# A change to a kernel

A Trainium2 kernel in raw Bass. Each change is traced through the code before it is run; then its result is given, and at the end why.

## The inputs

From the reference program:

~~~python
D_MODEL = 1024
BATCH = 1
SEQ = 2048
DEPTH = 1
PLE_DIM = 256
HG_HEADS = 8
HG_KEY = 128
HG_VAL = 128
HG_KWIDTH = HG_HEADS * HG_KEY
HG_WIDTH = HG_HEADS * HG_VAL
HG_CHUNK = 64
S5_GROUP = 16
S5_WIDTH = 512
S5_GROUPS = S5_WIDTH // S5_GROUP
S5_STATE = 64
DT_MIN = 0.001
DT_MAX = 0.1
NORM_EPS = 1e-6
IN_SIZES = (HG_KWIDTH, HG_KWIDTH, HG_WIDTH, HG_WIDTH, S5_WIDTH, S5_WIDTH, D_MODEL, D_MODEL)
IN_COLS = HG_KWIDTH * 2 + HG_WIDTH * 2 + S5_WIDTH * 2 + D_MODEL * 2
kernel_name = "hybrid_hgrn2_s5_gated_block"
_drawn_inputs = setup_inputs
def setup_inputs(seed: int = 0) -> dict:
    key = jax.random.key(seed)
    ks = jax.random.split(key, 24)
    n = lambda k, shape, scale: jax.random.normal(k, shape, jnp.float32) * scale
    L, G, N, C = DEPTH, S5_GROUPS, S5_STATE, S5_GROUP
    a_im_base = jnp.pi * jnp.arange(N, dtype=jnp.float32)
    return {
        "x": n(ks[0], (BATCH, SEQ, D_MODEL), 1.0),
        "p": n(ks[1], (DEPTH, BATCH, SEQ, PLE_DIM), 1.0),
        "norm_g": 1.0 + n(ks[2], (L, D_MODEL), 0.02),
        "w_in": n(ks[3], (L, D_MODEL, IN_COLS), D_MODEL ** -0.5),
        "hg_lb": n(ks[4], (DEPTH + 1, HG_KWIDTH), 0.1),
        "hg_norm_g": 1.0 + n(ks[5], (L, HG_WIDTH), 0.02),
        "w_o_hg": n(ks[6], (L, HG_WIDTH, D_MODEL), HG_WIDTH ** -0.5),
        "s5_a_re": -0.5 + n(ks[7], (L, G, N), 0.01),
        "s5_a_im": a_im_base[None, None, :] + n(ks[8], (L, G, N), 0.01),
        "s5_log_dt": jax.random.uniform(ks[9], (L, G), jnp.float32, math.log(DT_MIN), math.log(DT_MAX)),
        "s5_b_re": n(ks[10], (L, G, N, C), (2.0 * C) ** -0.5),
        "s5_b_im": n(ks[11], (L, G, N, C), (2.0 * C) ** -0.5),
        "s5_c_re": n(ks[12], (L, G, C, N), N ** -0.5),
        "s5_c_im": n(ks[13], (L, G, C, N), N ** -0.5),
        "s5_d": n(ks[14], (L, G, C), 1.0),
        "w_glu": n(ks[15], (L, S5_WIDTH, 2 * S5_WIDTH), S5_WIDTH ** -0.5),
        "b_glu": n(ks[16], (L, 2 * S5_WIDTH), 0.01),
        "w_o_s5": n(ks[17], (L, S5_WIDTH, D_MODEL), S5_WIDTH ** -0.5),
        "w_out": n(ks[18], (L, D_MODEL, D_MODEL), D_MODEL ** -0.5),
        "ple_norm_g": 1.0 + n(ks[19], (L, D_MODEL), 0.02),
        "w_ple": n(ks[20], (L, PLE_DIM, D_MODEL), PLE_DIM ** -0.5),
        "w_ple_gate": n(ks[21], (L, D_MODEL, D_MODEL), D_MODEL ** -0.5),
        "final_norm_g": 1.0 + n(ks[22], (D_MODEL,), 0.02),
    }
def setup_inputs(seed=0):
    import zlib
    import numpy as np
    out = dict(_drawn_inputs(seed))
    spreads = {}
    factors = {'norm_g': 4.389,
     'hg_norm_g': 60.724,
     's5_a_re': 64.0,
     's5_a_im': 52.616,
     's5_log_dt': 53.472,
     's5_b_re': 64.0,
     's5_b_im': 64.0,
     's5_c_re': 64.0,
     's5_c_im': 64.0,
     'b_glu': 168.24,
     'ple_norm_g': 200.0,
     'final_norm_g': 22.472,
     'p': 3.542,
     'w_ple': 3.544,
     'w_ple_gate': 5.042}
    for name, (base, spread) in spreads.items():
        noise = np.random.default_rng([zlib.crc32(name.encode()), seed]).standard_normal(out[name].shape)
        drawn = base * np.exp(spread * noise) if base else spread * noise
        out[name] = __import__('jax').numpy.asarray(drawn.astype(out[name].dtype))
    for name, factor in factors.items():
        out[name] = (out[name] * factor).astype(out[name].dtype)
    return out
~~~

## The kernel

This version passes the check below. Parts that the changes do not touch are left out, as marked.

~~~python
from contextlib import ExitStack
import concourse.bass as bass
from concourse import mybir
F32 = mybir.dt.float32
F32R = mybir.dt.float32r
U32 = mybir.dt.uint32
ALU = mybir.AluOpType
ACT = mybir.ActivationFunctionType
ds = bass.ds
P = 128
SEQ = 2048
D = 1024
KT = D // P
TT = 512
NT = SEQ // TT
HEADS = 8
CH = 64
NCH = TT // CH
NPAIR = TT // P
# ... lines 20 to 25 left out
GC = 16
NS = 64
SC = 8
NCK = SEQ // SC
# ... lines 30 to 43 left out
    def sb(self, name, shape, dt=F32):
        return self.stack.enter_context(self.nc.sbuf_tensor(f"{self.tag}_{name}", shape, dt))
    def ps(self, name, shape=(P, TT)):
        return self.stack.enter_context(self.nc.psum_tensor(f"{self.tag}_{name}", list(shape), F32))
    def sem(self, name):
        s = self.stack.enter_context(self.nc.semaphore(f"{self.tag}_{name}"))
        self.nums.append(s.num)
        return s
# ... lines 52 to 68 left out
    for half, src in enumerate(blocks):
# ... lines 70 to 74 left out
    for half in range(2):
        sp.wait_ge(c["prefetched"][half], 16 * number + 16)
        sp.sem_inc(raw_in[half], 16)
def phase_norm_in(nc, c, a, u_hi, u_lo):
    FIRST = 4
    with Bufs(nc, "n0") as m:
# ... lines 81 to 83 left out
        u = m.sb("u", [P, 4, TT])
        lb2 = m.sb("lb2", [P, 2, HEADS])
        lbm = m.sb("lbm", [P, HEADS])
        lbs = m.sb("lbs", [P, HEADS])
        ms = m.ps("ms", (P, NT, TT))
        first_in, x_in = [m.sem(f"first_in{i}") for i in range(FIRST)], [m.sem(f"x_in{i}") for i in range(1, NT)]
        small_in = m.sem("small_in")
        sq_done, ms_done, ln_done, rstd_done = (m.sem(n) for n in ("sq", "ms", "ln", "rstd"))
        u_done, hi_done, lo_done = (m.sem(n) for n in ("u", "hi", "lo"))
        ones_done, lb_done, lbe_done = m.sem("ones"), m.sem("lb"), m.sem("lbe")
        mk = m.sem("masks")
        block = m.block()
        @block.sync
        def _(sp):
            for i in range(FIRST):
                ks = slice(i * KT // FIRST, (i + 1) * KT // FIRST)
                sp.dma_start(xs[:, 0, ks], a["x"][:, ks, 0:TT]).then_inc(first_in[i], 16)
            for dst, src in ((c["norm_g"][:], a["norm_g"]), (c["ple_g"][:], a["ple_norm_g"]),
                             (c["fin_g"][:], a["final_norm_g"]), (c["hg_g"][:], a["hg_norm_g"]),
                             (c["b_glu"][:], a["b_glu"]), (lb2[:], a["hg_lb"])):
                sp.dma_start(dst, src).then_inc(small_in, 16)
            for t in range(1, NT):
                if t >= 3:
                    sp.wait_ge(u_done, KT * (t - 2))
                sp.dma_start(xs[:, t % 3], a["x"][:, :, t * TT:(t + 1) * TT]).then_inc(x_in[t - 1], 16)
            prefetch(sp, c, [a["w_in"][FB], a["w_in"][GB]])
        @block.gpsimd
        def _(pool):
            pool.memset(c["ones"][:], 1.0).then_inc(ones_done, 1)
            pool.memset(c["ident"][:], 0.0).then_inc(mk, 1)
            pool.memset(c["causal"][:], 1.0).then_inc(mk, 1)
            pool.memset(c["restart"][:], 1.0).then_inc(mk, 1)
            pool.wait_ge(mk, 3)
            pool.affine_select(out=c["ident"][:], in_=c["ident"][:], compare_op=ALU.not_equal, fill=1.0,
                               base=0, pattern=[[-1, P]], channel_multiplier=1).then_inc(mk, 1)
# ... lines 119 to 126 stand in the diff
            for n in range(NT * KT):
                t, k = n // KT, n % KT
                pe.wait_ge(sq_done, n + 1)
                pe.matmul(ms[:, t], c["ones"][:], sq[:, n % 2], start=k == 0, stop=k == KT - 1).then_inc(ms_done, 1)
        @block.scalar
        def _(act):
            def square(n):
                t, k = n // KT, n % KT
                if t == 0 and k % (KT // FIRST) == 0:
                    act.wait_ge(first_in[k // (KT // FIRST)], 16)
                elif k == 0:
                    act.wait_ge(x_in[t - 1], 16)
                if n >= 2:
                    act.wait_ge(ms_done, n - 1)
                act.activation(sq[:, n % 2], xs[:, t % 3, k], ACT.Square).then_inc(sq_done, 1)
            def one_over_rms(t):
                act.wait_ge(ms_done, KT * (t + 1))
                if t >= 2:
                    act.wait_ge(u_done, KT * (t - 1))
                act.activation(rstd[:, t % 2], ms[:, t], ACT.Ln, scale=1.0 / D, bias=c["eps"][:]).then_inc(ln_done, 1)
                act.wait_ge(ln_done, t + 1)
                act.activation(rstd[:, t % 2], rstd[:, t % 2], ACT.Exp, scale=-0.5).then_inc(rstd_done, 1)
            for k in range(KT):
                square(k)
            act.preload_act_table_set("natural_log_exp_and_others")
            act.wait_ge(lb_done, 1)
            one_over_rms(0)
            act.wait_ge(lb_done, 3)
            act.activation(lb2[:], lb2[:], ACT.Exp).then_inc(lbe_done, 1)
            for t in range(NT):
                for k in range(KT):
                    n = t * KT + k
                    act.wait_ge(u_done, n + 1)
                    act.activation(u_hi[:, k, t * TT:(t + 1) * TT], u[:, n % 4], ACT.Copy).then_inc(hi_done, 1)
                    if t + 1 < NT and k < KT // 2:
# ... lines 162 to 166 left out
        def _(dve):
            def split_lo(n):
                t, k = n // KT, n % KT
                dve.wait_ge(hi_done, n + 1)
                at = slice(t * TT, (t + 1) * TT)
                dve.tensor_tensor(u_lo[:, k, at], u[:, n % 4], u_hi[:, k, at].bitcast(F32), ALU.subtract).then_inc(lo_done, 1)
            dve.memset(c["eps"][:], EPS).then_inc(lb_done, 1)
            dve.wait_ge(small_in, 16 * 6)
            dve.tensor_tensor(lbm[:], lb2[:, 0], lb2[:, 1], ALU.max).then_inc(lb_done, 1)
            dve.wait_ge(lb_done, 2)
            dve.tensor_tensor(lb2[:], lb2[:], lbm[:].rearrange("p (a h) -> p a h", a=1).to_broadcast([P, 2, HEADS]),
                              ALU.subtract).then_inc(lb_done, 1)
            for t in range(NT):
                dve.wait_ge(rstd_done, t + 1)
                for k in range(KT):
                    n = t * KT + k
                    if n >= 4:
                        dve.wait_ge(lo_done, n - 3)
                    dve.scalar_tensor_tensor(u[:, n % 4], xs[:, t % 3, k], c["norm_g"][:, k:k + 1], rstd[:, t % 2],
                                             ALU.mult, ALU.mult).then_inc(u_done, 1)
                    if n >= 2:
                        split_lo(n - 2)
                if t == 0:
                    dve.wait_ge(lbe_done, 1)
                    dve.tensor_tensor(lbs[:], lb2[:, 0], lb2[:, 1], ALU.add).then_inc(lb_done, 1)
                    dve.wait_ge(lb_done, 4)
                    dve.reciprocal(lbs[:], lbs[:]).then_inc(lb_done, 1)
                    dve.wait_ge(lb_done, 5)
                    dve.tensor_tensor(c["lb"][:], lb2[:, 0], lbs[:], ALU.mult).then_inc(lb_done, 1)
                    dve.wait_ge(lb_done, 6)
                    dve.tensor_scalar(c["omlb"][:], c["lb"][:], -1.0, 1.0, ALU.mult, ALU.add).then_inc(lb_done, 1)
                    dve.tensor_scalar(c["nomlb"][:], c["lb"][:], 1.0, None, ALU.subtract).then_inc(lb_done, 1)
            split_lo(NT * KT - 2)
            split_lo(NT * KT - 1)
def phase_hgrn(nc, c, a, u_hi, u_lo):
    STEPS = HEADS * NT
    KIND = [FB, GB, IB, QB]
    with Bufs(nc, "hg") as m:
        raw = c["raw"]
        w_hi = m.sb("w_hi", [P, 4, KT, P], F32R)
        w_lo = m.sb("w_lo", [P, 4, KT, P], F32R)
# ... lines 208 to 215 stand in the diff
        ivn = m.sb("ivn", [P, NPAIR, P])
        sT = m.sb("sT", [P, NPAIR, P])
        osq = m.sb("osq", [P, TT])
# ... lines 219 to 225 stand in the diff
        pf, pg, pi, pq = (m.ps(n) for n in ("pf", "pg", "pi", "pq"))
        pk, pv, psc, po = (m.ps(n) for n in ("pk", "pv", "psc", "po"))
        raw_in = [m.sem(f"raw_in{i}") for i in range(2)]
        w_hi_done, w_lo_done, proj_done = m.sem("w_hi"), m.sem("w_lo"), m.sem("proj")
        turned, kv_done, o_done, ms_done = (m.sem(n) for n in ("turned", "kv", "o", "ms"))
        sigf, sigg, iv_done, lf_done = (m.sem(n) for n in ("sigf", "sigg", "ivc", "lfd"))
        coef_done, e2_done, e1_done = m.sem("coefd"), m.sem("e2"), m.sem("e1")
        ivn_done, osq_done, ln_done, rstd_done = (m.sem(n) for n in ("ivn", "osqd", "ln", "rstdd"))
# ... lines 234 to 239 stand in the diff
        block = m.block()
        def heads(engine, head):
            head(0, True, False)
            with engine.Fori(1, HEADS - 1) as h:
                head(h, False, False)
            head(HEADS - 1, False, True)
        @block.sync
        def _(sp):
            def head(h, first, last):
                for kind in range(2 if first else 0, 4):
                    sp.wait_ge(w_lo_done, h * 4 + kind - 1)
                    sp.dma_start(raw[:, kind % 2], a["w_in"][ds(h + KIND[kind], 1)].rearrange("a p k c -> (a p) k c")
                                 ).then_inc(raw_in[kind % 2], 16)
            prefetched(sp, c, 0, raw_in)
            heads(sp, head)
            sp.wait_ge(w_lo_done, HEADS * 4)
            prefetch(sp, c, [a["w_in"][UB], a["w_in"][UB + 1]])
            sp.wait_ge(y_done, STEPS)
            sp.dma_start(a["o_gated"][HEADS - 1, :, (NT - 1) * TT:], y[:]).then_inc(last_out, 16)
            sp.wait_ge(last_out, 16)
        @block.gpsimd
        def _(pool):
            def head(h, first, last):
                for t in range(NT - 1 if last else NT):
                    pool.wait_ge(y_done, h * NT + t + 1)
                    pool.dma_start(a["o_gated"][ds(h, 1), :, t * TT:(t + 1) * TT].rearrange("a p n -> (a p) n"),
                                   y[:]).then_inc(o_out, 16)
            pool.memset(sT[:], 0.0).then_inc(zeroed, 1)
            heads(pool, head)
            pool.wait_ge(o_out, 16 * STEPS - 16)
        @block.tensor
        def _(pe):
            def project(n, t, kind, new_weights):
                if new_weights:
                    pe.wait_ge(w_lo_done, n + kind + 1)
                out = (pf, pg, pi, pq)[kind]
                at = slice(t * TT, (t + 1) * TT)
                for k in range(KT):
                    ins = split_matmuls(pe, out[:], w_hi[:, kind, k], w_lo[:, kind, k], u_hi[:, k, at], u_lo[:, k, at],
# ... lines 279 to 319 stand in the diff
                pe.matmul(psc[:], ones_r[:], osq_lo[:], start=False, stop=True).then_inc(ms_done, 1)
            def head(h, first, last):
                for t in range(NT):
                    n = h * NT + t
                    recur = not (first and t == 0)
                    if recur:
                        pe.wait_ge(sigf, n)
                    project(n, t, 0, t == 0)
                    if recur:
                        turn(n - 1, first and t == 1)
                        pe.wait_ge(sg_done, n)
                    project(n, t, 1, t == 0)
                    if recur:
                        outer(n - 1)
                    project(n, t, 2, t == 0)
                    if recur:
                        attend(n - 1, first and t == 1)
                    project(n, t, 3, t == 0)
                    if recur:
                        mean_square(n - 1)
            heads(pe, head)
            turn(STEPS - 1, False)
            outer(STEPS - 1)
            attend(STEPS - 1, False)
            mean_square(STEPS - 1)
        @block.scalar
        def _(act):
            def round_weights(h, kind):
                act.wait_ge(raw_in[kind % 2], (h * 2 + kind // 2 + 1) * 16)
                act.activation(w_hi[:, kind], raw[:, kind % 2], ACT.Copy).then_inc(w_hi_done, 1)
            def turned_iv(s):
                act.wait_ge(turned, s * 3 * NPAIR + 2 * NPAIR)
                act.activation(ivn[:].rearrange("p a n -> p (a n)"), pv[:], ACT.Copy).then_inc(ivn_done, 1)
            def norm(s, first):
                act.wait_ge(o_done, (s + 1) * NPAIR)
                if not first:
                    act.wait_ge(yn_done, s)
                act.activation(osq[:], po[:], ACT.Square).then_inc(osq_done, 1)
# ... lines 358 to 360 left out
                act.activation(osq[:], psc[:], ACT.Ln, scale=1.0 / P, bias=c["eps"][:]).then_inc(ln_done, 1)
                act.wait_ge(ln_done, s + 1)
                act.activation(osq[:], osq[:], ACT.Exp, scale=-0.5).then_inc(rstd_done, 1)
            def head(h, first, last):
                for t in range(NT):
# ... lines 366 to 369 left out
                    if recur:
                        act.wait_ge(ke_done, n)
                    act.activation(sig[:], pf[:], ACT.Sigmoid).then_inc(sigf, 1)
                    if split:
                        round_weights(h + 1, 0)
                    if recur:
                        turned_iv(n - 1)
                    act.wait_ge(proj_done, n * 4 + 2)
                    if not first or t >= 2:
                        act.wait_ge(y_done, n - 1)
                    act.activation(sg[:, t % 2], pg[:], ACT.Sigmoid).then_inc(sigg, 1)
                    act.preload_act_table_set("natural_log_exp_and_others")
                    act.wait_ge(lfin_done, n + 1)
                    act.activation(lf[:], lf[:], ACT.Ln).then_inc(lf_done, 1)
                    if split:
                        round_weights(h + 1, 1)
                    act.wait_ge(arg_done, n + 1)
                    act.activation(coef[:], coef[:], ACT.Exp).then_inc(coef_done, 1)
                    act.wait_ge(d_done, n + 1)
                    act.activation(b[:], lf[:], ACT.Exp, scale=-1.0).then_inc(e2_done, 1)
                    act.activation(lf[:], lf[:], ACT.Exp).then_inc(e1_done, 1)
                    act.wait_ge(proj_done, n * 4 + 3)
                    act.activation(iv[:], pi[:], ACT.Copy).then_inc(iv_done, 1)
                    if split:
                        round_weights(h + 1, 2)
                    if recur:
                        norm(n - 1, first and t == 1)
                    if split:
                        act.wait_ge(proj_done, n * 4 + 4)
                        round_weights(h + 1, 3)
            act.activation(ones_r[:], c["ones"][:], ACT.Copy).then_inc(ones_done, 1)
            for kind in range(4):
                round_weights(0, kind)
            heads(act, head)
            turned_iv(STEPS - 1)
            norm(STEPS - 1, False)
        @block.vector
        def _(dve):
# ... lines 408 to 413 stand in the diff
                dve.tensor_tensor(w_lo[:, kind], raw[:, kind % 2], w_hi[:, kind].bitcast(F32),
                                  ALU.subtract).then_inc(w_lo_done, 1)
            def turned_scores(s):
                dve.wait_ge(turned, (s + 1) * 3 * NPAIR)
                dve.tensor_copy(ken[:].rearrange("p a n -> p (a n)"), pk[:]).then_inc(ken_done, 1)
# ... lines 419 to 438 stand in the diff
            def gate(s, h, t):
                dve.wait_ge(rstd_done, s + 1)
                if not (isinstance(s, int) and s == 0):
                    dve.wait_ge(o_out, s * 16)
                dve.scalar_tensor_tensor(y[:], po[:], c["hg_g"][:, ds(h, 1)], osq[:], ALU.mult, ALU.mult).then_inc(yn_done, 1)
                dve.wait_ge(yn_done, s + 1)
                dve.tensor_tensor(y[:], y[:], sg[:, t % 2], ALU.mult).then_inc(y_done, 1)
            def head(h, first, last):
                for t in range(NT):
                    n = h * NT + t
                    recur = not (first and t == 0)
                    split = t == NT - 1 and not last
                    if recur:
                        dve.wait_ge(qe_done, n)
                    dve.wait_ge(sigf, n + 1)
                    dve.tensor_scalar(lf[:], sig[:], c["omlb"][:, ds(h, 1)], c["lb"][:, ds(h, 1)], ALU.mult,
                                      ALU.add).then_inc(lfin_done, 1)
                    if split:
                        split_weights(h + 1, 0)
                    if recur:
                        turned_scores(n - 1)
                        carry_state(n - 1, t == 1)
                    dve.wait_ge(sigg, n + 1)
                    dve.tensor_tensor(sg[:, t % 2], pg[:], sg[:, t % 2], ALU.mult).then_inc(sg_done, 1)
                    dve.wait_ge(lf_done, n + 1)
                    dve.tensor_tensor_scan(b[:], c["restart"][:], lf[:], 0.0, ALU.mult, ALU.add).then_inc(scan_done, 1)
                    if split:
                        split_weights(h + 1, 1)
                    dve.wait_ge(scan_done, n + 1)
                    dve.wait_ge(r_done, 2 * n + 1)
                    dve.tensor_tensor(col(R[:, 1:NCH + 1]), ends, mids, ALU.subtract).then_inc(r_done, 1)
                    dve.wait_ge(r_done, 2 * n + 2)
                    dve.tensor_tensor(col(coef[:]), col(R[:, 0:NCH]), mids, ALU.add).then_inc(arg_done, 1)
                    dve.tensor_tensor(chunks(lf), chunks(b), mids.to_broadcast([P, NCH, CH]), ALU.subtract).then_inc(d_done, 1)
# ... lines 473 to 486 stand in the diff
                        split_weights(h + 1, 3)
            for kind in range(4):
                split_weights(0, kind)
            dve.memset(R[:], 0.0).then_inc(r_done, 1)
            dve.wait_ge(zeroed, 1)
            heads(dve, head)
            turned_scores(STEPS - 1)
            carry_state(STEPS - 1, False)
            split_square(STEPS - 1)
            gate(STEPS - 1, HEADS - 1, NT - 1)
def phase_s5(nc, c, a, u_hi, u_lo):
    NB, U_BLOCKS, Z_BLOCKS = 24, S5KT, 2 * S5KT
    NL = 2 * SC + 1
    NW = NCK // NT
    with Bufs(nc, "s5") as m:
        raw = c["raw"]
        w_hi = m.sb("w_hi", [P, 2, KT, P], F32R)
        w_lo = m.sb("w_lo", [P, 2, KT, P], F32R)
        stage = m.sb("stage", [P, NT, TT])
        are, aim, dt = m.sb("are", [P, PAIRS]), m.sb("aim", [P, PAIRS]), m.sb("dt", [P, PAIRS])
        bre, bim = m.sb("bre", [P, PAIRS, GC]), m.sb("bim", [P, PAIRS, GC])
        cre, cim = m.sb("cre", [P, PAIRS, GC]), m.sb("cim", [P, PAIRS, GC])
        dd = m.sb("dd", [GC, 2, PAIRS])
        kk = m.sb("kk", [P, NL])
        nn = m.sb("nn", [P, NCK])
        adt, turns = m.sb("adt", [P, PAIRS]), m.sb("turns", [P, PAIRS])
        mag, tn = m.sb("mag", [P, PAIRS, NL]), m.sb("tn", [P, PAIRS, NL])
        lr, li = m.sb("lr", [P, PAIRS, NL]), m.sb("li", [P, PAIRS, NL])
        den, nr = m.sb("den", [P, PAIRS]), m.sb("nr", [P, PAIRS])
        sr, si, st = m.sb("sr", [P, PAIRS]), m.sb("si", [P, PAIRS]), m.sb("st", [P, PAIRS])
        rho = m.sb("rho", [P, PAIRS])
        f_hi, f_lo = m.sb("f_hi", [P, PAIRS]), m.sb("f_lo", [P, PAIRS])
        bb = m.sb("bb", [P, 2, GC])
        X = m.sb("X", [P, 2, SC, GC])
        Z = m.sb("Z", [P, 2, SC + 1, GC])
        mt = m.sb("mt", [P, SC + 1, GC])
        w_in_t = m.sb("w_in_t", [P, 2, P])
        msb = m.sb("msb", [GC, 2, SC, GC])
# ... lines 525 to 532 left out
        py = [m.ps(f"py{q}") for q in range(2)]
# ... lines 534 to 537 left out
        sig_done, staged, stored = m.sem("sig"), m.sem("staged"), m.pool_dma_sem("stored")
# ... lines 539 to 541 left out
        xz_done, turned_done, msb_done, intra_in = m.sem("xz"), m.sem("turned"), m.sem("msb_d"), m.sem("intra_in")
# ... lines 543 to 558 left out
        def _(sp):
            def load_weights(b, r):
                sp.dma_start(raw[:, r], a["w_in"][ds(b + UB, 1)].rearrange("a p k c -> (a p) k c")).then_inc(raw_in[r], 16)
            def load_u(p, r):
                for q in range(2):
                    src = a["us"][ds(p * 2 + q, 1)].rearrange("a c j n -> (a j) c n")
                    sp.dma_start(U[:, r, q], src).then_inc(u_in[r], 16)
            def body(b, p, r, first, last):
# ... lines 567 to 579 left out
                for j in range(SC):
                    rows = slice(j * GC, (j + 1) * GC)
                    sp.dma_start(w_intra[rows, r, :, j * GC:P], msb[:, :, 0:SC - j].rearrange("c q j d -> c q (j d)")
                                 ).then_inc(intra_in, 16)
            prefetched(sp, c, 1, raw_in)
            for dst, src in ((are[:], a["s5_a_re"]), (aim[:], a["s5_a_im"]), (bre[:], a["s5_b_re"]), (bim[:], a["s5_b_im"]),
                             (cre[:], a["s5_c_re"]), (cim[:], a["s5_c_im"]), (dd[:], a["s5_d"]),
                             (dt[0:NS], a["s5_log_dt"][0:1].to_broadcast([NS, PAIRS])),
                             (dt[NS:P], a["s5_log_dt"][1:2].to_broadcast([NS, PAIRS]))):
# ... lines 589 to 597 left out
        def _(pool):
# ... lines 599 to 607 left out
            def store_y(p, r):
                pool.wait_ge(gelu_done, p + 1)
                for q in range(2):
                    dst = a["ys"][ds(p * 2 + q, 1)].rearrange("a c j n -> (a j) c n")
                    pool.dma_start(dst, ysb[:, r, q]).then_inc(ys_out[r], 16)
            def body(b, p, r, first, last):
                if p is not None and not first:
                    store_y(p - 1, 1 - r)
                for t in range(NT):
# ... lines 617 to 620 left out
                    else:
                        out = a["silu_z"][b - U_BLOCKS:b - U_BLOCKS + 1] if p is None else a["gates"][ds(p, 1)]
# ... lines 623 to 630 left out
        def _(pe):
            def project(b, r, t, first, ks=range(KT)):
                if not first and ks[0] == 0:
                    pe.wait_ge(staged, (b - 1) * NT + t + 1)
                at = slice(t * TT, (t + 1) * TT)
                for k in ks:
                    ins = split_matmuls(pe, ps[t][:], w_hi[:, r, k], w_lo[:, r, k], u_hi[:, k, at], u_lo[:, k, at],
                                        k == 0, k == KT - 1)
                if ks[-1] == KT - 1:
                    ins.then_inc(proj_done, 1)
            def body(b, p, r, first, last):
# ... lines 642 to 645 left out
                if p is not None:
# ... lines 647 to 649 left out
                    for q in range(2):
                        pe.transpose(px[:, q * P:(q + 1) * P], X[:, q].rearrange("p j c -> p (j c)"), c["ident"][:])
                    for q in range(2):
                        rows = slice(q * NS, (q + 1) * NS)
                        for k in range(2):
                            ins = pe.matmul(py[q][0:GC, NCK:NCK + P], bb[rows, k],
                                            Z[rows, k, 0:SC].rearrange("p j c -> p (j c)"), start=k == 0, stop=k == 1)
                    ins.then_inc(mats_done, 1)
                project(b, r, 1, head, range(3, KT))
                project(b, r, 2, head, range(0, 2))
                if p is not None:
# ... lines 661 to 664 left out
                    for k in range(2):
                        for q in range(2):
                            ins = pe.matmul(pin[q * NS:(q + 1) * NS, k * NCK:(k + 1) * NCK], w_in_t[:, k, q * NS:(q + 1) * NS],
                                            U[:, r, q], start=True, stop=True)
                    ins.then_inc(pin_done, 1)
                project(b, r, 2, head, range(2, KT))
                project(b, r, 3, head)
                if p is not None:
# ... lines 673 to 676 left out
                    for k in range(2):
                        for q in range(2):
                            rows = slice(q * NS, (q + 1) * NS)
                            ins = pe.matmul(py[q][:, 0:NCK], Z[rows, k, 1:SC + 1].rearrange("p j c -> p (j c)"),
                                            Hp[rows, k], start=False, stop=k == 1)
                    ins.then_inc(y_done, 1)
            slots(pe, body)
        @block.scalar
        def _(act):
            n_par = [0]
            def par(ins):
                n_par[0] += 1
                ins.then_inc(par_act, 1)
# ... lines 690 to 692 left out
            def gelu(p, r):
# ... lines 694 to 696 left out
                for q in range(2):
                    ins = act.activation(ysb[:, r, q], py[q][:, 0:NCK], ACT.Gelu_apprx_tanh)
                ins.then_inc(gelu_done, 1)
# ... lines 700 to 732 left out
        def _(dve):
            def split_weights(b, r):
                dve.wait_ge(w_hi_done, b + 1)
                dve.tensor_tensor(w_lo[:, r], raw[:, r], w_hi[:, r].bitcast(F32), ALU.subtract).then_inc(w_lo_done, 1)
            n_par = [0]
            def par(ins):
                n_par[0] += 1
                ins.then_inc(par_dve, 1)
                dve.wait_ge(par_dve, n_par[0])
            def parameters():
                bk = lambda x: x[:].rearrange("p (a b) -> p a b", b=1).to_broadcast([P, PAIRS, NL])
                bn = kk[:].rearrange("p (a b) -> p a b", a=1).to_broadcast([P, PAIRS, NL])
# ... lines 745 to 751 left out
                par(dve.tensor_scalar(li[:], tn[:], MAGIC, MAGIC, ALU.add, ALU.subtract))
                par(dve.tensor_tensor(tn[:], tn[:], li[:], ALU.subtract))
                par(dve.tensor_scalar(lr[:], tn[:], 0.25, None, ALU.add))
                par(dve.tensor_scalar(li[:], lr[:], MAGIC, MAGIC, ALU.add, ALU.subtract))
                dve.tensor_tensor(lr[:], lr[:], li[:], ALU.subtract).then_inc(chain, 1)
                dve.wait_ge(chain, 1)
                par(dve.tensor_copy(li[:], tn[:]))
                par(dve.tensor_scalar(f_hi[:], at(tn, SC), 192.0, 192.0, ALU.add, ALU.subtract))
                par(dve.tensor_tensor(f_lo[:], at(tn, SC), f_hi[:], ALU.subtract))
# ... lines 761 to 766 left out
                par(dve.tensor_tensor(den[:], den[:], st[:], ALU.add))
                par(dve.reciprocal(den[:], den[:]))
                par(dve.tensor_scalar(nr[:], at(lr, 1), 1.0, None, ALU.subtract))
                par(dve.tensor_tensor(sr[:], nr[:], are[:], ALU.mult))
                par(dve.tensor_tensor(st[:], at(li, 1), aim[:], ALU.mult))
                par(dve.tensor_tensor(sr[:], sr[:], st[:], ALU.add))
# ... lines 773 to 775 left out
                par(dve.tensor_tensor(si[:], si[:], st[:], ALU.subtract))
                par(dve.tensor_tensor(si[:], si[:], den[:], ALU.mult))
            LINKS = 38
            def pair(p, r, first):
                n = [0]
                def link(ins):
                    n[0] += 1
                    ins.then_inc(chain, 1)
                    dve.wait_ge(chain, p * LINKS + (n[0] + 1))
                pc = ds(p, 1)
                power = lambda x, j0, nj: x[:, pc, j0:j0 + nj].rearrange("p a j -> p j a").to_broadcast([P, nj, GC])
                chan = lambda x, nj: x.to_broadcast([P, nj, GC])
                sin, cos = trig[:, 0], trig[:, 1]
                def matrices():
# ... lines 790 to 793 left out
                    link(dve.scalar_tensor_tensor(bb[:, 0], flat(bre), sr[:, pc], mt[:, 0], ALU.mult, ALU.subtract))
                    link(dve.tensor_scalar(mt[:, 0], flat(bim), sr[:, pc], None, ALU.mult))
                    link(dve.scalar_tensor_tensor(bb[:, 1], flat(bre), si[:, pc], mt[:, 0], ALU.mult, ALU.add))
# ... lines 797 to 799 left out
                    link(dve.tensor_tensor(X[:, 0], X[:, 0], mt[:, 0:SC], ALU.subtract))
                    link(dve.tensor_tensor(X[:, 1], power(lr, rev, SC), chan(bb[:, 1:2], SC), ALU.mult))
                    link(dve.tensor_tensor(mt[:, 0:SC], power(li, rev, SC), chan(bb[:, 0:1], SC), ALU.mult))
                    link(dve.tensor_tensor(X[:, 1], X[:, 1], mt[:, 0:SC], ALU.add))
                    link(dve.tensor_tensor(Z[:, 0], power(lr, 0, SC + 1), chan(cre[:, pc], SC + 1), ALU.mult))
                    link(dve.tensor_tensor(mt[:], power(li, 0, SC + 1), chan(cim[:, pc], SC + 1), ALU.mult))
                    link(dve.tensor_tensor(Z[:, 0], Z[:, 0], mt[:], ALU.subtract))
                    link(dve.tensor_tensor(Z[:, 1], power(lr, 0, SC + 1), chan(cim[:, pc], SC + 1), ALU.mult))
                    link(dve.tensor_tensor(mt[:], power(li, 0, SC + 1), chan(cre[:, pc], SC + 1), ALU.mult))
                    link(dve.scalar_tensor_tensor(Z[:, 1].rearrange("p j c -> p (j c)"), Z[:, 1].rearrange("p j c -> p (j c)"),
                                                  -1.0, mt[:].rearrange("p j c -> p (j c)"), ALU.mult, ALU.subtract))
                    dve.sem_inc(xz_done, 1)
                def angles():
                    link(dve.tensor_scalar(t1[:], nn[:], f_hi[:, pc], None, ALU.mult))
                    link(dve.tensor_scalar(t2[:], t1[:], MAGIC, MAGIC, ALU.add, ALU.subtract))
                    link(dve.tensor_tensor(t1[:], t1[:], t2[:], ALU.subtract))
                    link(dve.scalar_tensor_tensor(t1[:], nn[:], f_lo[:, pc], t1[:], ALU.mult, ALU.add))
                    link(dve.tensor_scalar(t2[:], t1[:], MAGIC, MAGIC, ALU.add, ALU.subtract))
                    link(dve.tensor_tensor(sin, t1[:], t2[:], ALU.subtract))
                    link(dve.tensor_scalar(t1[:], sin, 0.25, None, ALU.add))
                    link(dve.tensor_scalar(t2[:], t1[:], MAGIC, MAGIC, ALU.add, ALU.subtract))
                    dve.tensor_tensor(cos, t1[:], t2[:], ALU.subtract).then_inc(ang_done, 1)
                def taps():
# ... lines 823 to 825 left out
                    for q in range(2):
                        src = py[q][0:GC, NCK:NCK + P]
                        dve.tensor_copy(msb[:, q, 1:SC].rearrange("c j d -> c (j d)"), src[:, GC:P])
                        dve.scalar_tensor_tensor(msb[:, q, 0], c["ident"][0:GC, 0:GC], dd[:, q, pc], src[:, 0:GC],
                                                 ALU.mult, ALU.add).then_inc(msb_done, 1)
                def states():
# ... lines 832 to 836 left out
                    link(dve.tensor_tensor(xt[:, 0], xt[:, 0], t1[:], ALU.add))
                    link(dve.tensor_tensor(xt[:, 1], im, cos, ALU.mult))
                    link(dve.tensor_tensor(t2[:], re, sin, ALU.mult))
                    link(dve.tensor_tensor(xt[:, 1], xt[:, 1], t2[:], ALU.subtract))
                    for k in range(2):
                        link(dve.tensor_tensor_scan(xt[:, k], rho[:, pc].to_broadcast([P, NCK]), xt[:, k], 0.0, ALU.mult, ALU.add))
# ... lines 843 to 845 left out
                    link(dve.tensor_tensor(Hp[:, 0, 1:], Hp[:, 0, 1:], t1[:, 0:last], ALU.subtract))
                    link(dve.tensor_tensor(Hp[:, 1, 1:], xt[:, 0, 0:last], sin[:, 0:last], ALU.mult))
                    link(dve.tensor_tensor(t2[:, 0:last], xt[:, 1, 0:last], cos[:, 0:last], ALU.mult))
                    link(dve.tensor_tensor(Hp[:, 1, 1:], Hp[:, 1, 1:], t2[:, 0:last], ALU.add))
                    assert n[0] == LINKS
                    dve.sem_inc(hp_done, 1)
                return matrices, angles, taps, states
            def body(b, p, r, first, last):
                if p is not None:
                    matrices, angles, taps, states = pair(p, r, first)
# ... lines 856 to 866 left out
                if p is not None:
                    taps()
                    states()
# ... lines 870 to 876 left out
def phase_tail(nc, c, a):
# ... lines 878 to 887 left out
    with Bufs(nc, "t") as m:
# ... lines 889 to 916 left out
        r_set, r_hi_done, r_done = m.sem("r_set"), m.sem("r_hi"), m.sem("r_done")
# ... lines 918 to 944 left out
        def following(sec, body, t, i, by):
# ... lines 946 to 950 left out
            both = seq + nxt
            return both[at + by] if at + by < len(both) else None
# ... lines 953 to 971 left out
        def y_source(k, t):
            return a["ys"].rearrange("(k g) c j n -> k (g c) j n", k=S5KT)[k, :, :, ds(t * (TT // SC), TT // SC)]
        @block.sync
        def _(sp):
# ... lines 976 to 980 left out
            def load_ein(sec, i, t_data):
                src, js = {"glu": (a["silu_z"], [i]), "os5": (a["gates"][KT:2 * KT], [2 * i, 2 * i + 1]),
                           "ohg": (a["gates"][0:KT], [i])}.get(sec, (None, []))
                for j in js:
# ... lines 985 to 989 left out
                    sp.dma_start(ein[:, quarter], src[j, :, ds(t_data * TT, TT)]).then_inc(ein_in[quarter], 16)
# ... lines 991 to 1026 left out
        def _(pool):
            def load_xa(n, half, what, k, t):
# ... lines 1029 to 1032 left out
                elif what == "o":
                    src = a["o_gated"][k, :, ds(t * TT, TT)]
                else:
                    src = a["p"][:, k, ds(t * TT, TT)]
                pool.dma_start(xa[:, half], src).then_inc(xa_in[half], 16)
            def load_h(t):
                pool.dma_start(h[:], a["x"][:, :, ds(t * TT, TT)]).then_inc(h_in, 16)
            def store(t):
                for k in range(KT):
                    pool.wait_ge(fin_done, t * KT + k + 1)
                    pool.sem_inc(pool_waits, 1)
                    pool.dma_start(a["out"][k, :, ds(t * TT, TT)], h[:, k]).then_inc(stored, 16)
# ... lines 1045 to 1082 left out
        def _(pe):
# ... lines 1084 to 1088 left out
            def unit(sec, t, body, u, i, first, last):
                pe.wait_ge(w_lo_done, u + 1)
                kt, half = KTS[sec], parity(sec, body, t, i)
                def input_ready(k):
                    if sec == "ohg":
                        pe.wait_ge(x_lo_done, x_number(t - 1, not first, "o", k)[0] + 1)
                    elif sec == "out":
                        pe.wait_ge(r_done, r_index("ohg", t, body, k) + 1)
                    elif sec == "os5":
                        pe.wait_ge(r_done, r_index("glu", t, body, k) + 1)
# ... lines 1099 to 1103 left out
                for bl in range(KT // kt):
# ... lines 1105 to 1108 left out
                    for k in range(kt):
                        if i == 0 and bl == 0:
                            input_ready(k)
                        at = slice((bl * kt + k) * P, (bl * kt + k + 1) * P)
                        ins = split_matmuls(pe, ps[x.bank][:], w_hi[:, half, at], w_lo[:, half, at], hi[:, k], lo[:, k],
                                            k == 0, k == kt - 1)
                    ins.then_inc(filled[x.bank], 1)
# ... lines 1116 to 1122 left out
        def _(act):
# ... lines 1124 to 1154 left out
            def unit(sec, t, body, u, i, first, last):
                blocks = KT // KTS[sec]
                for bl in range(blocks):
# ... lines 1158 to 1180 left out
                    elif sec == "pgate":
                        act.wait_ge(filled[x.bank], x.use + 1)
                        n, half = r_index(sec, t, body, j), slot(sec, body, j, "r")
                        act.wait_ge(r_done, n - 1)
# ... lines 1185 to 1187 left out
                        act.wait_ge(r_done, n + 1)
# ... lines 1189 to 1208 left out
        def _(dve):
            def split_weights(number, half):
                dve.wait_ge(w_hi_done, number + 1)
                dve.tensor_tensor(w_lo[:, half], raw[:, half], w_hi[:, half].bitcast(F32), ALU.subtract).then_inc(w_lo_done, 1)
            def hi_number(sec, t, body, j):
                return j if not body else t * 12 + (4 + (0 if sec == "ohg" else 8) + j)
            def split_r(sec, t, body, j):
                half, buf = slot(sec, body, j, "r"), acts_z if sec == "glu" else acts_b
                dve.wait_ge(r_hi_done, hi_number(sec, t, body, j) + 1)
                dve.tensor_tensor(buf[1][:, j], r[:, half], buf[0][:, j].bitcast(F32), ALU.subtract).then_inc(r_done, 1)
            def add_square(number, start, sums):
# ... lines 1220 to 1224 left out
                else:
                    dve.wait_ge(summed, number)
                    dve.tensor_tensor(sumsq[:], sumsq[:], sq[:], ALU.add).then_inc(summed, 1)
# ... lines 1228 to 1234 left out
            def split_norm(t, k):
                dve.wait_ge(n_hi_done, t * KT + k + 1)
                dve.tensor_tensor(acts_a[1][:, k], xn[:, k % 2], acts_a[0][:, k].bitcast(F32), ALU.subtract).then_inc(n_lo_done, 1)
            def unit(sec, t, body, u, i, first, last):
# ... lines 1239 to 1247 left out
                for bl in range(blocks):
# ... lines 1249 to 1251 left out
                    if sec == "glu" and bl == 1:
                        n, half = r_index(sec, t, body, i), slot(sec, body, i, "r")
                        gate = tile(sec, t, j - 1, body)
                        if body or i >= 2:
                            dve.wait_ge(r_done, n - 1)
                        dve.wait_ge(drained[gate.bank], gate.use + 1)
                        dve.wait_ge(filled[x.bank], x.use + 1)
                        dve.scalar_tensor_tensor(r[:, half], p_, c["b_glu"][:, i:i + 1], sgb[:, i % 2], ALU.add, ALU.mult
# ... lines 1260 to 1270 left out
                    elif sec == "ohg":
                        n, half = r_index(sec, t, body, j), slot(sec, body, j, "r")
                        dve.wait_ge(r_done, n - 1)
# ... lines 1274 to 1277 left out
                        dve.tensor_tensor(r[:, half], r[:, half], mp[:, j], ALU.add).then_inc(r_set, 1)
                        while_rounded()
                        split_r(sec, t, body, j)
                    elif sec == "out":
# ... lines 1282 to 1284 left out
                        dve.tensor_tensor(h[:, j], p_, h[:, j], ALU.add).then_inc(drained[x.bank], 1)
                        add_square(t * 16 + j, j == 0, t * 2)
                    elif sec == "pgate":
# ... lines 1288 to 1291 left out
                        dve.tensor_tensor(h[:, j], h[:, j], r[:, half], ALU.add).then_inc(r_done, 1)
# ... lines 1293 to 1301 left out
            def split_x(t, body, what, k):
# ... lines 1303 to 1309 left out
                dve.tensor_tensor(lo, src, hi, ALU.subtract).then_inc(x_lo_done, 1)
# ... lines 1311 to 1322 left out
def build(nc, a):
    with ExitStack() as keep, Bufs(nc, "c") as m:
        Bufs.keep = keep
        c = dict(norm_g=m.sb("norm_g", [P, KT]), ple_g=m.sb("ple_g", [P, KT]), fin_g=m.sb("fin_g", [P, KT]),
                 hg_g=m.sb("hg_g", [P, HEADS]), b_glu=m.sb("b_glu", [P, KT]), lb=m.sb("lb", [P, HEADS]),
                 omlb=m.sb("omlb", [P, HEADS]), nomlb=m.sb("nomlb", [P, HEADS]), eps=m.sb("eps", [P, 1]),
                 ones=m.sb("ones", [P, P]), ident=m.sb("ident", [P, P]), causal=m.sb("causal", [P, P]),
# ... lines 1330 to 1356 left out
    half = glu.shape[0] // 2
# ... lines 1358 to 1378 left out
~~~

## The check

Each version is built for the chip and then run in the instruction-level simulator with its race detector on. The run must end, and the outputs must be finite and agree with the reference within bounds. A version can fail by a data race, a semaphore race, a deadlock, NaN or inf, wrong values, a read of memory that it has not written, or a refusal by the build. The simulator fills memory that was never written with NaN and refuses most reads of bytes that still belong to an earlier tile. The race detector takes semaphore waits and drains, with what follows from them, as order. Queue order serves between TensorE's matmuls and transposes, except in the row-tile case below; on another engine it does not order a compute instruction's write after an earlier compute instruction's read, whatever the distance. It also counts as data races, when nothing orders them, two engines on one PSUM bank and 32-partition quadrant, reads included; two matmuls from different row tiles of one tiling mode into one bank and quadrant; and two Pool instructions in which different Q7 cores both read or both write the same 16 partitions, the cores being counted from each operand's start partition. A wait on an engine's compute instruction covers its earlier compute instructions. Most reads of SBUF or PSUM bytes last written under another tensor's name are refused, padding included.

## Change 1, to the kernel above

~~~diff
--- before.py
+++ after.py
@@ -119,8 +119,6 @@
             pool.affine_select(out=c["causal"][:], in_=c["causal"][:], compare_op=ALU.is_ge, fill=0.0,
                                base=0, pattern=[[1, P]], channel_multiplier=-1).then_inc(mk, 1)
             pool.memset(c["restart"][:].rearrange("p (n j) -> p n j", j=CH)[:, :, 0:1], 0.0).then_inc(mk, 1)
-            pool.wait_ge(mk, 5)
-            pool.memset(c["causal"][0:CH, CH:P], 0.0).then_inc(mk, 1)
         @block.tensor
         def _(pe):
             pe.wait_ge(ones_done, 1)
@@ -208,8 +206,8 @@
         sig = m.sb("sig", [P, TT])
         lf = m.sb("lf", [P, TT])
         b = m.sb("b", [P, TT])
-        qe = m.sb("qe", [P, TT])
-        ke = m.sb("ke", [P, TT])
+        qe = m.sb("qe", [P, NPAIR, 4, CH])
+        ke = m.sb("ke", [P, NPAIR, 4, CH])
         iv = m.sb("iv", [P, TT])
         sg = m.sb("sg", [P, 2, TT])
         ken = m.sb("ken", [P, NPAIR, P])
@@ -219,7 +217,7 @@
         osq_hi, osq_lo = m.sb("osq_hi", [P, TT], F32R), m.sb("osq_lo", [P, TT], F32R)
         ones_r = m.sb("ones_r", [P, P], F32R)
         y = m.sb("y", [P, TT])
-        S = m.sb("S", [P, NCH, P])
+        S = m.sb("S", [P, NPAIR, P])
         G = m.sb("G", [P, P])
         R = m.sb("R", [P, NCH + 1])
         coef = m.sb("coef", [P, NCH])
@@ -234,6 +232,7 @@
         ken_done, masked, states, sg_done = (m.sem(n) for n in ("kend", "masked", "states", "sgd"))
         lfin_done, scan_done, arg_done, d_done = (m.sem(n) for n in ("lfin", "scan", "arg", "d"))
         ke_done, qe_done, yn_done, y_done = (m.sem(n) for n in ("ked", "qed", "yn", "yd"))
+        k_far_done, q_far_done = m.sem("kfar"), m.sem("qfar")
         r_done, g_done = m.sem("r"), m.sem("g")
         osq_hi_done, osq_lo_done, ones_done = m.sem("osq_hi_d"), m.sem("osq_lo_d"), m.sem("ones_d")
         zeroed, o_out, last_out = m.sem("zeroed"), m.pool_dma_sem("o_out"), m.sem("last_out")
@@ -279,41 +278,38 @@
                                         k == 0, k == KT - 1)
                 ins.then_inc(proj_done, 1)
             def turn(s, first):
-                pe.wait_ge(ke_done, s + 1)
+                pe.wait_ge(k_far_done, s + 1)
                 if not first:
-                    pe.wait_ge(g_done, s * NCH)
+                    pe.wait_ge(g_done, s * NPAIR)
                 for p in range(NPAIR):
                     at = slice(p * P, (p + 1) * P)
-                    pe.transpose(pk[:, at], ke[:, at], c["ident"][:]).then_inc(turned, 1)
+                    pe.transpose(pk[:, at], ke[:, p, 1:3].rearrange("p a j -> p (a j)"), c["ident"][:]).then_inc(turned, 1)
                 pe.wait_ge(iv_done, s + 1)
                 for p in range(NPAIR):
                     at = slice(p * P, (p + 1) * P)
                     pe.transpose(pv[:, at], iv[:, at], c["ident"][:]).then_inc(turned, 1)
-                pe.wait_ge(qe_done, s + 1)
+                pe.wait_ge(q_far_done, s + 1)
                 if not first:
                     pe.wait_ge(ln_done, s)
                 for p in range(NPAIR):
-                    at = slice(p * P, (p + 1) * P)
-                    pe.matmul(psc[:, at], ke[:, at], qe[:, at], start=True, stop=True).then_inc(turned, 1)
+                    near, both = slice(p * P + CH, (p + 1) * P), slice(p * P, (p + 1) * P)
+                    pe.matmul(psc[0:CH, both], ke[:, p, 0], qe[:, p, 0:2].rearrange("p a j -> p (a j)"), start=True, stop=True)
+                    pe.matmul(psc[CH:P, near], ke[:, p, 2], qe[:, p, 2], start=True, stop=True).then_inc(turned, 1)
             def outer(s):
                 pe.wait_ge(ken_done, s + 1)
                 pe.wait_ge(ivn_done, s + 1)
-                for j in range(NCH):
-                    rows = slice(j % 2 * CH, j % 2 * CH + CH)
-                    out = (pk, pv)[j % 2][:, j // 2 * P:j // 2 * P + P]
-                    ins = pe.matmul(out, ken[rows, j // 2], ivn[rows, j // 2], start=True, stop=True)
-                ins.then_inc(kv_done, 1)
+                for p in range(NPAIR):
+                    pe.matmul(pk[:, p * P:(p + 1) * P], ken[:, p], ivn[:, p], start=True, stop=True).then_inc(kv_done, 1)
             def attend(s, first):
                 pe.wait_ge(masked, s + 1)
                 if not first:
                     pe.wait_ge(yn_done, s)
                 for p in range(NPAIR):
-                    for j in (2 * p, 2 * p + 1):
-                        pe.wait_ge(states, s * NCH + j + 1)
-                        at = slice(j * CH, (j + 1) * CH)
-                        pe.matmul(po[:, at], S[:, j], qe[:, at], start=j % 2 == 0, stop=False, skip_group_check=True)
-                    pe.matmul(po[:, p * P:(p + 1) * P], ivn[:, p], sT[:, p], start=False, stop=True,
-                              skip_group_check=True).then_inc(o_done, 1)
+                    pe.wait_ge(states, s * NPAIR + p + 1)
+                    at = slice(p * P, (p + 1) * P)
+                    pe.matmul(po[:, at], S[:, p], qe[:, p, 0:2].rearrange("p a j -> p (a j)"), start=True, stop=False,
+                              skip_group_check=True)
+                    pe.matmul(po[:, at], ivn[:, p], sT[:, p], start=False, stop=True, skip_group_check=True).then_inc(o_done, 1)
             def mean_square(s):
                 pe.wait_ge(osq_lo_done, s + 1)
                 pe.matmul(psc[:], ones_r[:], osq_hi[:], start=True, stop=False)
@@ -408,6 +404,8 @@
             mids = b[:].rearrange("p (n j) -> p n j", j=CH)[:, :, CH // 2 - 1:CH // 2]
             ends = b[:].rearrange("p (n j) -> p n j", j=CH)[:, :, CH - 1:CH]
             chunks = lambda x: x[:].rearrange("p (n j) -> p n j", j=CH)
+            own = lambda x: x[:].rearrange("p a (b c) j -> p (a b) (c j)", c=2)[:, :, 0:CH]
+            second = coef[:].rearrange("p (a b) -> p a b", b=2)[:, :, 1:2].to_broadcast([P, NPAIR, CH])
             col = lambda x: x.rearrange("p (n a) -> p n a", a=1)
             def split_weights(h, kind):
                 dve.wait_ge(w_hi_done, h * 4 + kind + 1)
@@ -419,20 +417,18 @@
                 dve.copy_predicated(sT[:], c["causal"][:].rearrange("p (a n) -> p a n", a=1).to_broadcast([P, NPAIR, P]).bitcast(U32),
                                     psc[:].rearrange("p (a n) -> p a n", a=NPAIR)).then_inc(masked, 1)
             def carry_state(s, new_head):
-                dve.wait_ge(kv_done, s + 1)
-                for j in range(NCH):
-                    kv = (pk, pv)[j % 2][:, j // 2 * P:j // 2 * P + P]
-                    if new_head and j == 0:
+                for p in range(NPAIR):
+                    kv = pk[:, p * P:(p + 1) * P]
+                    if new_head and p == 0:
                         dve.memset(S[:, 0], 0.0).then_inc(states, 1)
-                        dve.wait_ge(states, s * NCH + 1)
+                        dve.wait_ge(kv_done, s * NPAIR + 1)
                         dve.tensor_copy(G[:], kv).then_inc(g_done, 1)
                         continue
-                    if j == 0:
-                        dve.wait_ge(coef_done, s + 1)
-                    dve.wait_ge(g_done, s * NCH + j)
-                    dve.tensor_scalar(S[:, j], G[:], coef[:, j:j + 1], None, ALU.mult).then_inc(states, 1)
-                    dve.wait_ge(states, s * NCH + j + 1)
-                    dve.tensor_tensor(G[:], kv, S[:, j], ALU.add).then_inc(g_done, 1)
+                    dve.wait_ge(g_done, s * NPAIR + p)
+                    dve.tensor_scalar(S[:, p], G[:], coef[:, 2 * p:2 * p + 1], None, ALU.mult).then_inc(states, 1)
+                    dve.wait_ge(states, s * NPAIR + p + 1)
+                    dve.wait_ge(kv_done, s * NPAIR + p + 1)
+                    dve.scalar_tensor_tensor(G[:], S[:, p], coef[:, 2 * p + 1:2 * p + 2], kv, ALU.mult, ALU.add).then_inc(g_done, 1)
             def split_square(s):
                 dve.wait_ge(osq_hi_done, s + 1)
                 dve.tensor_tensor(osq_lo[:], osq[:], osq_hi[:].bitcast(F32), ALU.subtract).then_inc(osq_lo_done, 1)
@@ -473,14 +469,20 @@
                     dve.wait_ge(arg_done, n + 1)
                     dve.tensor_copy(R[:, 0:1], R[:, NCH:NCH + 1]).then_inc(r_done, 1)
                     dve.wait_ge(e2_done, n + 1)
-                    dve.scalar_tensor_tensor(ke[:], sig[:], 1.0, b[:], ALU.subtract, ALU.mult).then_inc(ke_done, 1)
+                    dve.scalar_tensor_tensor(own(ke), chunks(sig), 1.0, chunks(b), ALU.subtract, ALU.mult).then_inc(ke_done, 1)
+                    dve.wait_ge(ke_done, n + 1)
+                    dve.wait_ge(coef_done, n + 1)
+                    dve.tensor_tensor(ke[:, :, 1], ke[:, :, 0], second, ALU.mult).then_inc(k_far_done, 1)
                     if split:
                         split_weights(h + 1, 2)
                     if recur:
                         split_square(n - 1)
                     dve.wait_ge(proj_done, n * 4 + 4)
                     dve.wait_ge(e1_done, n + 1)
-                    dve.scalar_tensor_tensor(qe[:], pq[:], c["nomlb"][:, ds(h, 1)], lf[:], ALU.mult, ALU.mult).then_inc(qe_done, 1)
+                    dve.scalar_tensor_tensor(own(qe), chunks(pq), c["nomlb"][:, ds(h, 1)], chunks(lf), ALU.mult, ALU.mult
+                                             ).then_inc(qe_done, 1)
+                    dve.wait_ge(qe_done, n + 1)
+                    dve.tensor_tensor(qe[:, :, 1], qe[:, :, 2], second, ALU.mult).then_inc(q_far_done, 1)
                     if recur:
                         gate(n - 1, h - 1 if t == 0 else h, (t - 1) % NT)
                     if split:
~~~

### Trace

1. The hunks in order.
- Pool: drops `pool.wait_ge(mk, 5)` and the memset of `causal[0:CH, CH:P]`.
- `qe`, `ke` become [P, 4, 4, 64], 4 KiB per partition each instead of 2. `S` becomes [P, NPAIR, P], 2 KiB instead of 4.
- New semaphores `k_far_done`, `q_far_done`.
- `turn`: new waits, keys from slots 1:3, `psc` filled by two matmuls per pair.
- `outer`: four matmuls into `pk`, each incrementing `kv_done`; `pv` is no longer a target.
- `attend`: one S matmul per pair.
- DVE: views `own` and `second`; `carry_state` per pair with `kv_done` waited per pair; writes of the far slots of `ke` and `qe`.

2. Mask. The affine select keeps 1.0 where column minus partition is at least 0. The removed memset cleared rows 0:64, columns 64:128 (even-chunk keys, odd-chunk queries). These scores are now wanted, since `S` is kept per pair. The last Pool write to `causal` is the affine select. No printed wait refers to `mk` above 5.

3. Views. `own(ke)` merges (a b) into 8 steps of 128 elements and (c j) into a run of 128, then takes 0:64. That gives slots 0 and 2 of each pair, in chunk order, matching `chunks(sig)` [P, 8, 64]. `second` picks coef[1], coef[3], coef[5], coef[7] and broadcasts over 64. `ke[:, :, 1]` is [P, 4, 64]. All shapes agree, with at most one PSUM tensor input (`chunks(pq)`) in the DVE op.

4. Arithmetic. coef[j] is exp(end of j-1, minus mid of j-1, plus mid of j). For a pair e, o: slot 0 of `ke` is referred to mid e; slot 1, multiplied by coef[o], to mid o; slot 2 to mid o. The transpose takes slots 1:3, so kv is referred to mid o. G held at the previous mid times coef[2p] gives S at mid e; S times coef[2p+1] plus kv gives G at mid o. Queries in slots 0:2 are both referred to mid e: slot 1 is slot 2 times coef[o]. Scores: `ke` slot 0 against `qe` 0:2 and slot 2 against slot 2. The algebra holds. For a new head S is 0 and G is kv, also right.

5. Is every element of `psc` that DVE reads written? At s=0, p=0 the matmuls write rows 0:64, columns 0:128, and rows 64:128, columns 64:128. Rows 64:128, columns 0:64 are not written, and `mean_square(0)` fills the bank only later. `dve.copy_predicated(sT[:], ..., psc[:]...)` spans all 128 by 128 of each pair. So at s=0 the source operand covers never-written PSUM, NaN in the simulator. The mask is 0 there (column below partition) and `sT` was zeroed, so the NaN is not selected. From s=1 the block holds finite mean-square results, also masked. Whether a masked-off source element counts as a read is not settled by the printed lines; it remains a possible G.

6. Matmul pairs in `psc`. Both have K=128, one row tile; outputs start at partitions 0 and 64. Each start clears only its own quadrants' bits, and neither group accumulates. No loss.

7. Waits for the far slots. `ke` own increments `ke_done` to n+1, is waited for, then `coef_done` n+1 is waited for, then slot 1 is written. `turn(s)` waits `k_far_done` s+1, which covers the earlier own write. For `qe`, `q_far_done` does the same. Overwriting `qe` at n follows `proj_done` n*4+4, which comes after `attend(n-1)` on PE. Overwriting `ke` at n follows `turned` n*12, waited for in `turned_scores(n-1)`. The next write of `coef` follows `scan_done` n+1, a later DVE instruction than the reads in `carry_state(n-1)` and in the previous far writes. These close.

8. `S` reuse. The memset or `tensor_scalar` on `S[:, 0]` now comes before any `kv_done` wait. Could `attend(s-1)` still read S? `turned_scores(s)` runs just before and waits `turned` (s+1)*12, whose PE instruction follows `attend(s-1)`. That wait covers it.

9. Counts. `g_done` gains 4 per step: s=0 gives 1..4, and `turn(1)` waits 4. At s=1 the waits are 4, 5, 6, 7. `states` gains 4; `attend` waits s*4+p+1. `kv_done` gains 4, with waits s*4+1..s*4+4. No wait is unreachable. In PE order `outer(s)` precedes `attend(s)`, and `outer` needs only `ken_done` and `ivn_done`, so no cycle.

10. `kv_done` against the bank. `pk` is [P, 512] fp32: 2 KiB, exactly one bank, all four quadrants. `outer(0)`: after its two waits PE issues p=0 into columns 0:128 (`kv_done` 1), p=1 into 128:256 (2), p=2 (3), p=3 (4), with no wait between. DVE: the memset of `S[:, 0]`, `dve.wait_ge(kv_done, 1)`, then `dve.tensor_copy(G[:], kv)` reading `pk[:, 0:128]`. Is PE's p=1 write ordered against that read? kv_done of 1 covers only p=0, and PE waits on nothing from DVE before p=1. Neither side is ordered. The columns are disjoint, but bank and quadrants are the same, and the Trainium skill's PSUM page says such a pair of engines collides even at different addresses. The removed code waited for one increment after the last matmul of `outer`, which kept DVE away until all writes were done.

11. Middle trip, s=5, p=1: DVE waits `kv_done` 22 and reads `pk[:, 128:256]` while matmuls p=2 and p=3 (23, 24) are unordered with it. Only p=3 is safe. The last call, s=31, has the same shape. The pair occurs in every step.

12. Remaining places. `turned_iv` waits s*12+8, after all `pv` transposes; PE's following matmuls go to `psc`. `turned_scores` reads `pk` and `psc` after 12 per step. `norm` waits all four `o_done`. The next `turn` writes `pk` after `g_done` s*4. SBUF grows by 2 KiB net; the total cannot be formed.

13. Weighing. The unordered `pk` accesses of PE and DVE in one bank and all quadrants stand in the dependency structure on every schedule. The masked read of unwritten `psc` comes slightly earlier in time, but whether a masked-off source element counts as a read is not settled by the printed lines. The algebra and semaphore counts are sound. The forecast is a data race reported on `pk`, with G as the second possibility.

Verdict before the run: it fails with a data race (chance of passing: 6 in 100).

### Result

The version was refused by the build.

~~~text
AssertionError: ran out of SBUF while allocating tensor hg_S (dt.float32[128, 4, 128]); need 2048B, have 1600B (base=227744, top=229344)
  line 1378, in kernel: build(nc, dram)
  line 1338, in build: phase_hgrn(nc, c, a, u_hi, u_lo)
  line 220, in phase_hgrn: S = m.sb("S", [P, NPAIR, P])
  line 45, in sb: return self.stack.enter_context(self.nc.sbuf_tensor(f"{self.tag}_{name}", shape, dt))
~~~

## Trying a fix

`hg_S` asks for 2048 bytes at base 227744, and 1600 remain below 229344. `qe` and `ke` grew from 2048 to 4096 bytes each, while `S` fell from 4096 to 2048, so the net growth is 2048. The printed `G`, `R` and `coef` still follow. The shape `[P, NPAIR, 4, CH]` set it off: slot 3 is never used and only gives `own` its even step. Three slots make 3072 + 3072 + 2048 = 8192 bytes, the old sum, so `S` ends at 227744 as before. The own slots then need two writes. The patch also mends step 10's `pk` race, by waiting for all four `kv_done`, and step 5's unwritten `psc` block, by a full-width second matmul.

~~~diff
--- before.py
+++ after.py
@@ -207,6 +207,6 @@
         lf = m.sb("lf", [P, TT])
         b = m.sb("b", [P, TT])
-        qe = m.sb("qe", [P, NPAIR, 4, CH])
-        ke = m.sb("ke", [P, NPAIR, 4, CH])
+        qe = m.sb("qe", [P, NPAIR, 3, CH])
+        ke = m.sb("ke", [P, NPAIR, 3, CH])
         iv = m.sb("iv", [P, TT])
         sg = m.sb("sg", [P, 2, TT])
@@ -293,7 +293,8 @@
                     pe.wait_ge(ln_done, s)
                 for p in range(NPAIR):
-                    near, both = slice(p * P + CH, (p + 1) * P), slice(p * P, (p + 1) * P)
+                    both = slice(p * P, (p + 1) * P)
                     pe.matmul(psc[0:CH, both], ke[:, p, 0], qe[:, p, 0:2].rearrange("p a j -> p (a j)"), start=True, stop=True)
-                    pe.matmul(psc[CH:P, near], ke[:, p, 2], qe[:, p, 2], start=True, stop=True).then_inc(turned, 1)
+                    pe.matmul(psc[CH:P, both], ke[:, p, 2], qe[:, p, 1:3].rearrange("p a j -> p (a j)"),
+                              start=True, stop=True).then_inc(turned, 1)
             def outer(s):
                 pe.wait_ge(ken_done, s + 1)
@@ -405,5 +406,5 @@
             ends = b[:].rearrange("p (n j) -> p n j", j=CH)[:, :, CH - 1:CH]
             chunks = lambda x: x[:].rearrange("p (n j) -> p n j", j=CH)
-            own = lambda x: x[:].rearrange("p a (b c) j -> p (a b) (c j)", c=2)[:, :, 0:CH]
+            half = lambda x, k: x[:].rearrange("p (a j) -> p a j", j=P)[:, :, k * CH:(k + 1) * CH]
             second = coef[:].rearrange("p (a b) -> p a b", b=2)[:, :, 1:2].to_broadcast([P, NPAIR, CH])
             col = lambda x: x.rearrange("p (n a) -> p n a", a=1)
@@ -422,5 +423,5 @@
                     if new_head and p == 0:
                         dve.memset(S[:, 0], 0.0).then_inc(states, 1)
-                        dve.wait_ge(kv_done, s * NPAIR + 1)
+                        dve.wait_ge(kv_done, (s + 1) * NPAIR)
                         dve.tensor_copy(G[:], kv).then_inc(g_done, 1)
                         continue
@@ -428,5 +429,5 @@
                     dve.tensor_scalar(S[:, p], G[:], coef[:, 2 * p:2 * p + 1], None, ALU.mult).then_inc(states, 1)
                     dve.wait_ge(states, s * NPAIR + p + 1)
-                    dve.wait_ge(kv_done, s * NPAIR + p + 1)
+                    dve.wait_ge(kv_done, (s + 1) * NPAIR)
                     dve.scalar_tensor_tensor(G[:], S[:, p], coef[:, 2 * p + 1:2 * p + 2], kv, ALU.mult, ALU.add).then_inc(g_done, 1)
             def split_square(s):
@@ -470,5 +471,7 @@
                     dve.tensor_copy(R[:, 0:1], R[:, NCH:NCH + 1]).then_inc(r_done, 1)
                     dve.wait_ge(e2_done, n + 1)
-                    dve.scalar_tensor_tensor(own(ke), chunks(sig), 1.0, chunks(b), ALU.subtract, ALU.mult).then_inc(ke_done, 1)
+                    for k in range(2):
+                        ins = dve.scalar_tensor_tensor(ke[:, :, 2 * k], half(sig, k), 1.0, half(b, k), ALU.subtract, ALU.mult)
+                    ins.then_inc(ke_done, 1)
                     dve.wait_ge(ke_done, n + 1)
                     dve.wait_ge(coef_done, n + 1)
@@ -480,6 +483,8 @@
                     dve.wait_ge(proj_done, n * 4 + 4)
                     dve.wait_ge(e1_done, n + 1)
-                    dve.scalar_tensor_tensor(own(qe), chunks(pq), c["nomlb"][:, ds(h, 1)], chunks(lf), ALU.mult, ALU.mult
-                                             ).then_inc(qe_done, 1)
+                    for k in range(2):
+                        ins = dve.scalar_tensor_tensor(qe[:, :, 2 * k], half(pq, k), c["nomlb"][:, ds(h, 1)], half(lf, k),
+                                                       ALU.mult, ALU.mult)
+                    ins.then_inc(qe_done, 1)
                     dve.wait_ge(qe_done, n + 1)
                     dve.tensor_tensor(qe[:, :, 1], qe[:, :, 2], second, ALU.mult).then_inc(q_far_done, 1)
~~~

The three tensors sum to the passing version's bytes, so allocation should succeed. `ke_done` and `qe_done` still rise once per step, on the second write, and a wait on it covers the first. All `pk` reads now follow `outer`'s last matmul. The added scores, slot 2 keys against slot 1 queries, are finite and masked off. The remaining risk is a race or an access pattern hidden by the refusal, or a left-out line that relies on the old layout. Chance of passing: 84 in 100.

The patched version passed the check.

The run confirms that the patched version fits and passes; it was not run on a chip. The patch cures the shortage. It gives up the per-pair overlap: no `kv` is read before all four `outer` matmuls end. No run tested the `pk` wait or the `psc` block alone. "All `pk` reads now follow `outer`'s last matmul" is false: `turned_scores` copies `pk` into `ken` before that step's `outer`.

## Why change 1 failed

The rule that decides is the allocator's limit: the tensors held at once must fit the per-partition space. The Trainium skill's SBUF page gives the 224 KiB behind it. Before the change no slot was padding: `qe` and `ke` held one value per column of `TT`, and `G`, `R` and `coef` still fitted behind the larger `S`.

On a chip. The build refuses this version, so no program exists and nothing reaches a chip.

The trace in hindsight. Step 12 went wrong: "SBUF grows by 2 KiB net; the total cannot be formed." The growth was right, but it was closed without an attempt at the sum.

The declarations of `u_hi`, `u_lo`, `raw` and `restart` are left out, yet their uses give likely widths: 65536 B each for the first two, 8192 B for two halves of `raw`, 2048 B for `restart`. With the printed tensors, the constants and the skill page's 16 KiB scratch, an estimate reaches about 227.6 thousand bytes before `S`. The 2048 B of `S` itself then pass 229376, which is 224 KiB.

Step 1 noted the 4 KiB sizes, and step 3 found only slots 0 and 2 in `own`, with slot 1 between them, but neither asked whether slot 3 could be afforded.

Steps 10 and 11 describe a PE and DVE overlap on the `pk` bank. By the printed waits it is a real race, but the refusal came first and no run showed it. Step 13 should have ranked the build first. The patched version has neither that overlap nor step 5's unwritten `psc` block.

To carry over. When a change makes any on-chip tensor larger, add up the bytes per partition of all tensors held at once from shapes and indexing, scratch included, before studying order. Check whether a shrunken tensor really pays for the grown ones.
